# A change to a kernel

A Trainium2 kernel in raw Bass. Each change is traced through the code before it is run; then its result is given, and at the end why.

## The inputs

From the reference program:

~~~python
D_MODEL = 1024
BATCH = 1
SEQ = 1024
DEPTH = 1
DEC_BATCH = 8
DEC_SEQ = 8
PAST_LEN = 256
PAGE_SIZE = 128
CONV_WIDTH = D_MODEL // 2
SB_HEADS = 8
SB_HEAD_DIM = 64
SB_WIDTH = SB_HEADS * SB_HEAD_DIM
KSIZE = 3
D_FF = 2816
PLE_DIM = 256
Q_BLOCK = 128
EPS = 1e-6
SB_BIAS_INIT = -6.0
IN_SIZES = [CONV_WIDTH] * 3 + [SB_WIDTH] * 3 + [D_MODEL] * 2
N_IN = sum(IN_SIZES)
IN_SPLITS = np.cumsum(IN_SIZES)[:-1].tolist()
kernel_name = "gated_shortconv_stickbreaking_convffn_decode_step"
_drawn_inputs = setup_inputs
def setup_inputs(seed: int = 0) -> dict:
    key = jax.random.key(seed)
    ks = iter(jax.random.split(key, 40))
    f32 = jnp.float32
    n_pages = PAST_LEN // PAGE_SIZE
    n_used = DEC_BATCH * n_pages
    n_pool = n_used + n_used // 4
    def nrm(shape, scale=1.0):
        return jax.random.normal(next(ks), shape, f32) * scale
    def gain(shape):
        return 1.0 + 0.05 * jax.random.normal(next(ks), shape, f32)
    x_prompt = nrm((BATCH, SEQ, D_MODEL))
    x_sample = nrm((DEC_BATCH, DEC_SEQ, D_MODEL))
    cache_k = nrm((DEPTH, n_pool, PAGE_SIZE, SB_HEADS, SB_HEAD_DIM))
    cache_v = nrm((DEPTH, n_pool, PAGE_SIZE, SB_HEADS, SB_HEAD_DIM))
    state_conv = nrm((DEPTH, DEC_BATCH, KSIZE - 1, CONV_WIDTH))
    state_ffn_conv = nrm((DEPTH, DEC_BATCH, KSIZE - 1, 2 * D_FF))
    page_table = jax.random.permutation(next(ks), n_pool)[:n_used].reshape(DEC_BATCH, n_pages).astype(jnp.int32)
    p_prompt = nrm((DEPTH, BATCH, SEQ, PLE_DIM))
    p_sample = nrm((DEPTH, DEC_BATCH, DEC_SEQ, PLE_DIM))
    return {
        "x_prompt": x_prompt, "x_sample": x_sample,
        "cache_k": cache_k, "cache_v": cache_v,
        "state_conv": state_conv, "state_ffn_conv": state_ffn_conv,
        "page_table": page_table, "p_prompt": p_prompt, "p_sample": p_sample,
        "g_pre_mix": gain((DEPTH, D_MODEL)),
        "w_in": nrm((DEPTH, D_MODEL, N_IN), D_MODEL ** -0.5),
        "w_conv_a": nrm((DEPTH, KSIZE, CONV_WIDTH), KSIZE ** -0.5),
        "w_a": nrm((DEPTH, CONV_WIDTH, D_MODEL), CONV_WIDTH ** -0.5),
        "w_b": nrm((DEPTH, SB_WIDTH, D_MODEL), SB_WIDTH ** -0.5),
        "sb_bias": SB_BIAS_INIT + nrm((DEPTH, SB_HEADS), 0.1),
        "w_o": nrm((DEPTH, D_MODEL, D_MODEL), D_MODEL ** -0.5),
        "g_post_mix": gain((DEPTH, D_MODEL)),
        "g_pre_ffn": gain((DEPTH, D_MODEL)),
        "w_up": nrm((DEPTH, D_MODEL, 2 * D_FF), D_MODEL ** -0.5),
        "w_conv_f": nrm((DEPTH, KSIZE, 2 * D_FF), KSIZE ** -0.5),
        "b_conv_f": nrm((DEPTH, 2 * D_FF), 0.01),
        "w_down": nrm((DEPTH, D_FF, D_MODEL), D_FF ** -0.5),
        "g_post_ffn": gain((DEPTH, D_MODEL)),
        "w_ple": nrm((DEPTH, PLE_DIM, D_MODEL), PLE_DIM ** -0.5),
        "g_ple_gate": gain((DEPTH, D_MODEL)),
        "w_ple_gate": nrm((DEPTH, D_MODEL, D_MODEL), D_MODEL ** -0.5),
        "g_post_ple": gain((DEPTH, D_MODEL)),
    }
def setup_inputs(seed=0):
    import zlib
    import numpy as np
    out = dict(_drawn_inputs(seed))
    spreads = {}
    factors = {'sb_bias': 8.0, 'b_conv_f': 7.739, 'g_ple_gate': 5.719}
    for name, (base, spread) in spreads.items():
        noise = np.random.default_rng([zlib.crc32(name.encode()), seed]).standard_normal(out[name].shape)
        drawn = base * np.exp(spread * noise) if base else spread * noise
        out[name] = __import__('jax').numpy.asarray(drawn.astype(out[name].dtype))
    for name, factor in factors.items():
        out[name] = (out[name] * factor).astype(out[name].dtype)
    return out
~~~

## The kernel

This version passes the check below. Parts that the changes do not touch are left out, as marked.

~~~python
from contextlib import ExitStack, contextmanager
import concourse.bass as bass
from concourse import mybir
F32 = mybir.dt.float32
F32R = mybir.dt.float32r
I32 = mybir.dt.int32
ALU = mybir.AluOpType
ACT = mybir.ActivationFunctionType
ds = bass.ds
P = 128
D = 1024
KD = D // P
# ... lines 13 to 15 left out
TOK = SEQ + NS
GROUPS = [(0, 384), (384, 384), (768, 320)]
NG = 3
BLK = SEQ // P
CW = 512
NC4 = CW // P
# ... lines 22 to 30 left out
GAINS = ["g_pre_mix", "g_post_mix", "g_pre_ffn", "g_post_ffn", "g_ple_gate", "g_post_ple"]
STEPS = [(h, qh, kb) for h in range(2) for qh in range(2) for kb in range(4 * qh + 3, -1, -1)]
# ... lines 33 to 43 left out
def step_shape(s):
    if s == SAMPLE:
        return 0, 384, True, True, True
    h, qh, kb = STEPS[s]
    q0 = max(kb * P, qh * 512)
# ... lines 49 to 55 stand in the diff
        n += gap + k
        ends.append(n)
# ... lines 58 to 63 stand in the diff
    def __init__(self):
        self.base, self.turn = 0, None
    def at(self, d=0):
        v = self.base + d
        return v if self.turn is None else v + self.turn
    def step(self, k=1):
        self.base += k
        return self.at()
# ... lines 72 to 74 left out
        before = {c: c.base for c in adds}
# ... lines 76 to 82 left out
        c.base = before[c] + n * per
def build(nc, inp, out, gate_spill):
    with ExitStack() as ctx:
# ... lines 86 to 89 left out
        def at(name, shape, offset, dt=F32):
            size = 4
            for x in shape[1:]:
                size *= x
            assert BASE + offset + size <= TOP, (name, offset + size)
            return nc.alloc_sbuf_tensor_at(name, shape, dt, offset=BASE + offset)
# ... lines 96 to 131 left out
        ident = a.take("ident", [P, P])
        ones = a.take("ones", [P, P])
# ... lines 134 to 139 left out
        gains = a.take("gains", [P, 6 * KD])
        bias = a.take("bias", [P, 8])
# ... lines 142 to 146 left out
        ss = a.take("ss", [P, TOK])
# ... lines 148 to 153 left out
        gnat = a.take("gnat", [6 * KD, P])
        brow = a.take("brow", [1, 8])
# ... lines 156 to 188 left out
        a = Region(NORM + 2 * TOK * 4, RTOP)
        pl, ph = a.take("pl", [P, 2, TOK], F32R), a.take("ph", [P, 2, TOK], F32R)
        def f(t):
# ... lines 192 to 197 stand in the diff
        x_in = [sem(f"x_in{g}") for g in range(NG)]
        const_in = sem("const_in")
# ... lines 200 to 213 left out
        g_ss = sem("g_ss")
# ... lines 215 to 220 left out
        a_sq = sem("a_sq")
# ... lines 222 to 231 left out
        d_unit = sem("d_unit")
        d_r = sem("d_r")
        d_ms = sem("d_ms")
# ... lines 235 to 240 left out
        d_xlo = sem("d_xlo")
# ... lines 242 to 247 left out
        p_unit = sem("p_unit")
        p_m = sem("p_m")
        p_sum = sem("p_sum")
# ... lines 251 to 286 left out
        def part(t, g):
            o, w = GROUPS[g]
            return t[..., o:o + w]
# ... lines 290 to 299 left out
        def _(sp):
            def hold(sem_, value):
                sp.wait_ge(sem_, value)
                sp.sem_inc(sp_held, 1)
            job = Count()
            def load(parts):
                if job.base >= 2:
                    hold(d_lo, job.at(-1))
                s = job.base % 2
                for dst, src in parts(raw[s]):
                    sp.dma_start(dst, src).then_inc(raw_in[s], 16)
                job.step()
            def tall(w, col):
                def parts(r):
                    r = r[:, :].rearrange("p (k n) -> p k n", n=P)
                    return [(r[:, 4 * i:4 * i + 4, :], w[:, 4 * i:4 * i + 4, ds(col, P)]) for i in range(2)]
                return parts
# ... lines 317 to 319 left out
                    return [(r[:, i:i + 1, :], w[:, ds(k + i, 1), col:col + 512]) for i in range(2)]
                return parts
# ... lines 322 to 338 stand in the diff
            miscn.base = 2
            def rows_in(c):
                sp.dma_start(cwr[0:2 * NB, :], st_c[:, ds(c * P, P)]).then_inc(cwr_in, 16)
                sp.dma_start(cwr[2 * NB:2 * NB + 3, :], wc[:, ds(c * P, P)]).then_inc(cwr_in, 16)
            def cached(c, q, dst, src, done):
                for i in range(4):
                    e = 4 * q + i
                    pg, b = 1 - e // NB, e % NB
                    page = sp.value_load(pgt[0:1, b * PAGES + pg:b * PAGES + pg + 1], min_val=0, max_val=NPOOL - 1)
                    sp.dma_start(dst(q, i), src[ds(page, 1), :, ds(c * P, P)].rearrange("o p d -> p (o d)")).then_inc(done, 16)
# ... lines 349 to 352 left out
            def gate_out(c, n, back=0):
                half, sub = (n - 6) // 2, (n - 6) % 2
                for g in range(NG):
                    o, w = GROUPS[g]
                    hold(d_unit, unitn.at(3 * n + g + 1 - back))
# ... lines 358 to 364 stand in the diff
                keys(c, 2)
                load(in_job(c, 3))
                hold(p_m, miscn.at(3))
                keys(c, 3)
                for n in range(4, NIN):
                    load(in_job(c, n))
# ... lines 371 to 376 left out
                    if n == 7 and not last:
                        hold(p_m, miscn.at(11))
# ... lines 379 to 381 left out
                if not last:
                    load(in_job(c + 1, 0))
                    gate_out(c, NIN - 2)
                    load(in_job(c + 1, 1))
# ... lines 386 to 388 left out
                unitn.step(3 * NIN)
# ... lines 390 to 412 left out
            def gates(m, s):
                for h in range(2):
                    sp.dma_start(gat[2 * s + h][:, :], gate_spill[ds(h * KD + m, 1), :, :].rearrange("o p t -> p (o t)")).then_inc(gat_in[s], 16)
# ... lines 416 to 427 left out
            sp.dma_start(xn2[:, :, :], xp).then_inc(x2_in, 16)
            sp.dma_start(xn2s[:, :], xsm).then_inc(x2_in, 16)
# ... lines 430 to 432 left out
            def up_rows(t, misc):
                if misc is not None:
                    hold(p_m, misc)
                for h in range(2):
                    col = ds(t * P + h * FF, P)
                    sp.dma_start(fr[0:16, h, :], st_f[:, col]).then_inc(cwr_in, 16)
                    sp.dma_start(fr[16:19, h, :], wf[:, col]).then_inc(cwr_in, 16)
                    sp.dma_start(fr[19:20, h, :], inp["b_conv_f"][:, col]).then_inc(cwr_in, 16)
# ... lines 441 to 460 left out
            sp.dma_start(pn[:, 0:BLK, :], pp).then_inc(p_in, 16)
            sp.dma_start(pn[0:NS, BLK, :], psm).then_inc(p_in, 16)
# ... lines 463 to 476 left out
        def _(pool):
# ... lines 478 to 503 left out
            sqn = Count()
            def fold(gain):
# ... lines 506 to 510 left out
                else:
                    r = raw[s][:, :].rearrange("p (k n) -> p k n", n=P)
                    gv = gains[:, gain * KD:(gain + 1) * KD].unsqueeze(2).to_broadcast([P, KD, P])
                    g.tensor_tensor(r, r, gv, ALU.mult).then_inc(g_fold, 1)
                job.step()
            def add_square(gr):
                k = sqn.base
                if k:
                    pool.wait_ge(g_ss, gsn.at())
                gsn.step()
                pool.wait_ge(a_sq, sqn.step())
                w = GROUPS[gr][1]
                g.tensor_tensor(part(ss[:, :], gr), part(ss[:, :], gr), sq[k % 2][:, 0:w], ALU.add).then_inc(g_ss, 1)
# ... lines 524 to 536 stand in the diff
            for n in range(NIN - 2):
                fold(0)
            with loop(pool, 4, {job: 2, rawn[0]: 32, rawn[1]: 32}):
# ... lines 540 to 544 left out
            clear_sums()
            with loop(pool, 3, {job: 2, rawn[0]: 32, rawn[1]: 32, sqn: 6, gsn: 6}):
                for s in range(2):
                    for gr in range(NG):
                        add_square(gr)
                    fold(None)
            for s in range(2):
                for gr in range(NG):
                    add_square(gr)
# ... lines 554 to 563 left out
            pool.wait_ge(a_sq, sqn.at())
# ... lines 565 to 579 left out
            pool.wait_ge(p_unit, ENDS[LAST_UP])
# ... lines 581 to 594 left out
            for i, (gr, k) in enumerate(order):
                low(gr, k)
                sqn.step()
# ... lines 598 to 600 left out
            clear_sums()
            with loop(pool, 3, {job: 2, rawn[0]: 32, rawn[1]: 32, sqn: 6, gsn: 6}):
                for s in range(2):
                    fold(4)
                    for gr in range(NG):
                        add_square(gr)
            for s in range(2):
                for gr in range(NG):
                    add_square(gr)
# ... lines 610 to 612 left out
        @block.scalar
        def _(act):
            s_ = nc.scalar
# ... lines 616 to 621 stand in the diff
                act.wait_ge(a_self, me.step())
            fld = Count()
            def ends(j):
                if fld.turn is None:
                    return ENDS[j]
                n, per = turn_jobs
                return ENDS[j + n] - per + fld.turn
            def whi():
                s = job.base % 2
                act.wait_ge(g_fold, job.at(1))
                if job.base >= 2:
                    act.wait_ge(p_unit, ends(job.base - 2))
                s_.activation(wh[s][:, :], raw[s][:, :], ACT.Copy).then_inc(a_hi, 1)
                job.step()
            pmn = Count()
            def evac(ops, done=None):
                b = mb_[mis.base % 2]
                mis.step()
                if done is None:
                    act.wait_ge(p_m, pmn.step())
                else:
                    act.wait_ge(p_av, done)
                for i, (dst, src) in enumerate(ops(b)):
                    ins = s_.activation(dst, src, ACT.Copy)
# ... lines 646 to 653 stand in the diff
            def square_summed(src, gr, i):
                if i == 0:
                    act.wait_ge(g_ss, gsn.at())
                if i >= 2:
                    act.wait_ge(p_sum, smn.at(i - 1))
                k = sqn.base
                sqn.step()
                s_.activation(sq[k % 2][:, 0:GROUPS[gr][1]], src, ACT.Square).then_inc(a_sq, 1)
            def rsqrt(summed=False):
                for gr in range(NG):
                    if summed:
                        act.wait_ge(d_ms, msn.step())
                    else:
                        act.wait_ge(d_unit, unit.step())
                    then(s_.activation(part(rt[:, :], gr), part(ms[:, :], gr), ACT.Ln))
                    s_.activation(part(rt[:, :], gr), part(rt[:, :], gr), ACT.Exp, scale=-0.5).then_inc(a_rt, 1)
# ... lines 670 to 685 stand in the diff
                evac(lambda b: [(cwt[:, :], b[:, 0:19])])
                whi()
                evac(lambda b: [(pkT[:, 0:512], b[:, :])])
                whi()
                for q in range(1, 4):
                    evac(lambda b: [(pkT[:, q * 512:(q + 1) * 512], b[:, :])])
                whi()
                def natural(kind, g):
# ... lines 694 to 705 left out
                    evac(ops)
                    act.wait_ge(a_m, mis.at())
# ... lines 708 to 719 left out
                for n in range(SLOTS):
# ... lines 721 to 737 left out
                    if n < NSTEP:
# ... lines 739 to 746 left out
                        s_.activation(t, t, ACT.Ln, bias=1.0).then_inc(a_ln, 1)
# ... lines 748 to 751 left out
                    if n >= 3 and step_shape(n - 3)[4]:
# ... lines 753 to 761 left out
                        else:
                            h, qh, _ = STEPS[s]
# ... lines 764 to 773 left out
                act.wait_ge(a_m, mis.at())
                act.dma_start(cp_o[:, ds(c * P, P)], sot[0:2, 0, :]).then_inc(so_out, 16)
                evac(lambda b: [(sot[:, 1, :], b[0:2 * NB, 0:P])])
                act.wait_ge(a_m, mis.at())
# ... lines 778 to 785 left out
            act.wait_ge(p_unit, ENDS[39])
            act.wait_ge(d_unit, ENDS[39])
# ... lines 788 to 798 left out
            def merge_hi(m):
                for gr in range(NG):
                    act.wait_ge(d_x, mrg.step())
                    s_.activation(part(bh[:, ds(m, 1), :].rearrange("p o t -> p (o t)"), gr), ma[gr][:, 0:GROUPS[gr][1]],
# ... lines 803 to 805 left out
            with loop(act, 4, {fld: 12, job: 2, mrg: 6, xhn: 6, gn[0]: 32, gn[1]: 32}) as t:
                for s in range(2):
                    whi()
# ... lines 809 to 812 left out
            def squares(m):
                for gr in range(NG):
# ... lines 815 to 820 stand in the diff
                for s in range(2):
                    whi()
                    squares(t * 2 + s)
                fld.step(6)
            rsqrt()
            dxn = Count()
            dxn.base = 8 * NG
            def update(done, n):
                for gr in range(NG):
                    for k in range(KD):
# ... lines 831 to 833 left out
                        square_summed(part(y[:, k, :], gr), gr, gr * KD + k)
                smn.step(24)
            update(d_unit, unit)
            rsqrt(True)
            cgn, acn = Count(), Count()
            def rows(pr):
                evac(lambda b: [(fw[pr][:, :, :], b[:, 0:40].rearrange("p (h n) -> p h n", h=2))])
# ... lines 841 to 847 left out
            def states(t):
                act.wait_ge(so_out, soo.at())
                evac(lambda b: [(fsot[:, :, :], b[0:18, 0:2 * P].rearrange("r (h n) -> r h n", h=2))])
                act.wait_ge(a_m, mis.at())
# ... lines 852 to 855 left out
            def ffn(t, first):
# ... lines 857 to 862 left out
                if not first:
                    whi()
                    whi()
                    act.wait_ge(p_unit, unit.at(30))
# ... lines 867 to 884 left out
            act.wait_ge(p_sum, smn.at())
            u0 = unit.base
            def squares_of(m):
                for gr in range(NG):
                    act.wait_ge(d_unit, u0 + NG * m + gr + 1)
# ... lines 890 to 895 left out
            for i in range(2 * NG):
                act.wait_ge(p_unit, unit.step())
                gr, k = i // 2, i % 2
                s_.activation(part(ph[:, k, :], gr), ub[(unit.base - 1) % 3][:, 0:GROUPS[gr][1]], ACT.Copy).then_inc(a_xhi, 1)
# ... lines 900 to 913 left out
            def gate(m):
                for gr in range(NG):
                    act.wait_ge(d_unit, unit.step())
# ... lines 917 to 920 left out
            act.wait_ge(p_sum, smn.at())
# ... lines 922 to 933 left out
            for i in range(NG * KD):
# ... lines 935 to 937 left out
                act.wait_ge(p_unit, unit.step())
                b = ub[(unit.base - 1) % 3][:, 0:384].rearrange("p (b n) -> p b n", n=P)
# ... lines 940 to 952 left out
        def _(dve):
# ... lines 954 to 959 left out
            def wlo():
                s = job.base % 2
                dve.wait_ge(a_hi, job.step())
                v.tensor_tensor(wl[s][:, :], raw[s][:, :], f(wh[s][:, :]), ALU.subtract).then_inc(d_lo, 1)
# ... lines 964 to 970 stand in the diff
                else:
                    dve.wait_ge(p_sum, summed + KD * (gr + 1))
                    v.tensor_scalar(part(ms[:, :], gr), banks[3 + gr][:, 0:GROUPS[gr][1]], 1.0 / D, EPS, ALU.mult, ALU.add).then_inc(d_ms, 1)
                    msn.step()
            def newton(gr, summed=None):
                if summed is None:
                    dve.wait_ge(d_unit, unit.at())
                else:
                    dve.wait_ge(d_ms, msn.at())
                dve.wait_ge(a_rt, rtn.step())
                r0, m, r = (part(x[:, :], gr) for x in (rt, ms, rs))
                t = tmp[gr % 2][:, 0:GROUPS[gr][1]]
# ... lines 983 to 985 left out
            def rstat(summed=None):
                for gr in range(NG):
                    mean(gr, summed)
                for gr in range(NG):
                    newton(gr, summed)
                dve.wait_ge(d_r, rtn.at())
            dve.wait_ge(g_const, 2)
# ... lines 993 to 1005 stand in the diff
                v.tensor_tensor(dst, b, part(rs[:, :], gr), ALU.mult).then_inc(d_unit, 1)
            def conv(src, dsts, w, bcol, done):
                views = [(lambda j: src[:, j:j + SEQ], dsts[0]),
                         (lambda j: src[:, US:UW].rearrange("p (b t) -> p b t", t=NT + 2)[:, :, j:j + NT], dsts[1])]
                for j in range(3):
                    for i, (xv, d) in enumerate(views):
                        if j == 0 and bcol is None:
                            ins = v.tensor_scalar(d, xv(0), w[0], None, ALU.mult)
                        elif j == 0:
# ... lines 1015 to 1019 left out
                        elif i == 1:
# ... lines 1021 to 1024 left out
            def pair(c):
                v.tensor_copy(bias2[:, 0:2], bias[:, ds(c * 2, 2)])
                then(v.tensor_scalar(bias2[:, 2:4], bias[:, ds(c * 2, 2)], 1 / SCALE, None, ALU.mult))
# ... lines 1028 to 1034 left out
                dve.wait_ge(d_unit, unit.at())
# ... lines 1036 to 1043 left out
                dve.wait_ge(p_m, pm.at(5))
# ... lines 1045 to 1048 left out
                dve.wait_ge(a_m, mis.at(1))
                v.tensor_copy(us[:, :, 0:2], cwt[:, 0:16].rearrange("p (b t) -> p b t", t=2))
                taps = []
                def fill(i):
# ... lines 1053 to 1058 left out
                    if kind == 0:
                        for j, (d, cols) in enumerate(padded(uc, gr)):
                            ins = v.tensor_tensor(d, like(b[:, cols], d), like(part(rs[:, :], gr)[:, cols], d), ALU.mult)
                        ins.then_inc(d_unit, 1)
                    elif kind == 1:
                        scaled(tm1[:, 0:w], b, gr)
                        dve.wait_ge(d_unit, unit.at())
                        for d, cols in padded(uc, gr):
                            then(v.tensor_tensor(d, like(tm1[:, 0:w][:, cols], d), d, ALU.mult))
                        if gr == 2:
                            cc = cout[:, ds(c, 1), :].rearrange("p o t -> p (o t)")
                            wts = [cwt[:, 16 + j:17 + j] for j in range(3)]
                            dve.wait_ge(p_m, pm.at(0))
# ... lines 1072 to 1074 left out
                    elif kind == 2:
                        scaled(tm1[:, 0:w], b, gr)
                        dve.wait_ge(d_unit, unit.at())
# ... lines 1078 to 1123 left out
            for src, hi, lo in ((cout, ch, cl), (oT, oh, ol)):
                for k in range(NC4):
                    dve.wait_ge(a_xhi, xhn.step())
                    v.tensor_tensor(lo[:, k, :], src[:, k, :], f(hi[:, k, :]), ALU.subtract).then_inc(d_xlo, 1)
            sg, mg = Count(), Count()
            def merge(m, s):
# ... lines 1130 to 1132 left out
                for gr in range(NG):
                    b = bank(gr)
                    v.tensor_tensor(ma[gr][:, 0:GROUPS[gr][1]], b, part(gat[2 * s][:, :], gr), ALU.mult).then_inc(d_unit, 1)
                dve.wait_ge(a_sig, sg.at(2))
                sg.step(2)
                for gr in range(NG):
                    w = GROUPS[gr][1]
                    b = bank(gr)
                    v.tensor_tensor(mb[gr][:, 0:w], b, part(gat[2 * s + 1][:, :], gr), ALU.mult).then_inc(d_unit, 1)
                    dve.wait_ge(d_unit, unit.at())
                    v.tensor_tensor(ma[gr][:, 0:w], ma[gr][:, 0:w], mb[gr][:, 0:w], ALU.add).then_inc(d_x, 1)
                for gr in range(NG):
                    dve.wait_ge(a_xhi, xhn.step())
                    hi = part(bh[:, ds(m, 1), :].rearrange("p o t -> p (o t)"), gr)
                    lo = part(bl[:, ds(m, 1), :].rearrange("p o t -> p (o t)"), gr)
                    v.tensor_tensor(lo, ma[gr][:, 0:GROUPS[gr][1]], f(hi), ALU.subtract).then_inc(d_mrg, 1)
# ... lines 1149 to 1152 left out
            def plain(m):
                for gr in range(NG):
                    b = bank(gr)
                    v.tensor_copy(part(y[:, ds(m, 1), :].rearrange("p o t -> p (o t)"), gr), b).then_inc(d_unit, 1)
# ... lines 1157 to 1161 left out
            def normed(gain, gr, k):
                yy = part(y[:, k, :], gr)
                col = gain * KD + k
                v.scalar_tensor_tensor(out=yy, in0=yy, scalar=gains[:, col:col + 1], in1=part(rs[:, :], gr),
# ... lines 1166 to 1183 left out
                dve.wait_ge(d_t, tn.at(0 if i == len(order) else -1))
            def add_turned(gr, k):
                yy = part(y[:, k, :], gr)
# ... lines 1187 to 1193 stand in the diff
            pmf = Count()
            pmf.base = 2 + NC4 * PM_ITER
            fln, gln, acn = Count(), Count(), Count()
            dve.wait_ge(g_acc0, 1)
            def states_in(pr, back):
                dve.wait_ge(a_m, mf.at(back))
                for h, u in enumerate((ug, uv)):
# ... lines 1201 to 1203 left out
            def into(u):
                for gr in range(NG):
# ... lines 1206 to 1208 left out
                    ins.then_inc(d_unit, 1)
                dve.wait_ge(d_unit, unit.at())
# ... lines 1211 to 1218 left out
            def states_out(back):
                dve.wait_ge(p_m, pmf.at(back))
# ... lines 1221 to 1229 left out
            def act_lo(k):
                dve.wait_ge(a_xhi, xhn.step())
                v.tensor_tensor(fl[:, k, :], cg[:, :], f(fh[:, k, :]), ALU.subtract).then_inc(d_xlo, 1)
            def down_unit(m, gr):
                b = bank(gr)
                yy = part(y[:, m, :], gr)
                v.tensor_tensor(yy, yy, b, ALU.add).then_inc(d_unit, 1)
# ... lines 1237 to 1274 left out
            for half in range(2):
                wlo()
# ... lines 1277 to 1281 left out
            for i in range(6):
# ... lines 1283 to 1285 left out
                v.tensor_tensor(part(pl[:, k, :], gr), b, part(f(ph[:, k, :]), gr), ALU.subtract).then_inc(d_unit, 1)
# ... lines 1287 to 1291 left out
            for m in range(KD):
                if m % 4 == 0:
                    wlo()
                for gr in range(NG):
                    if m >= KD // 2:
                        next(res)
# ... lines 1298 to 1304 stand in the diff
                for gr in range(NG):
                    w = GROUPS[gr][1]
# ... lines 1307 to 1311 left out
            with loop(dve, 3, {job: 2, unit: 6, sgn: 6}) as t:
                for s in range(2):
                    wlo()
                    gate(t * 2 + s)
            wlo()
# ... lines 1317 to 1325 left out
            for _ in residual(5, low_added, add_high):
                pass
        @block.tensor
        def _(pe):
            t_ = nc.tensor
# ... lines 1331 to 1340 stand in the diff
                for i, (h, l, xhi, xlo) in enumerate(terms):
                    t_.matmul(b, h, xhi, start=(i == 0), stop=False)
                    t_.matmul(b, h, xlo, start=False, stop=False)
                    ins = t_.matmul(b, l, xhi, start=False, stop=(i == n - 1))
                ins.then_inc(p_unit, 1)
# ... lines 1346 to 1348 left out
            def tall(s, k):
                return wh[s][:, k * P:(k + 1) * P], wl[s][:, k * P:(k + 1) * P]
            def tile(gr, s, hi, lo, ks=range(KD), k0=0):
                products(gr, [(*tall(s, k), part(hi[:, k - k0, :], gr), part(lo[:, k - k0, :], gr)) for k in ks])
# ... lines 1353 to 1361 stand in the diff
                pe.wait_ge(a_sq, sqn.step())
                t_.matmul(banks[3 + gr][:, 0:GROUPS[gr][1]], ones[:, :], sq[j % 2][:, 0:GROUPS[gr][1]],
                          start=(k == 0), stop=(k == KD - 1), skip_group_check=True).then_inc(p_sum, 1)
            def misc():
                pe.wait_ge(a_m, mis.at(-1))
                b = mb_[mis.base % 2]
# ... lines 1368 to 1377 stand in the diff
                b = free_bank()
                for j, bl_ in enumerate(group_blocks(gr)):
                    if bl_ < BLK:
                        ins = turned(b[:, j * P:(j + 1) * P], nat[:, bl_, k * P:(k + 1) * P])
# ... lines 1382 to 1393 stand in the diff
                u0 = unit.base
                b = misc()
                pe.wait_ge(cwr_in, cwn.step(32))
                pe.sem_inc(pe_held, 1)
                turned(b[:, 0:19], cwr[:, :], 19).then_inc(p_m, 1)
                def past(q):
# ... lines 1400 to 1403 left out
                    ins.then_inc(p_m, 1)
                def new_rows(src, u, gr):
                    pe.wait_ge(d_unit, unit.at(u + gr + 1 - (unit.base - u0)))
                    b = misc()
                    for j, bl_ in enumerate(group_blocks(gr)):
                        w = block_rows(bl_)
                        ins = turned(b[0:w, j * P:(j + 1) * P], src[:, bl_ * P:bl_ * P + w])
                    ins.then_inc(p_m, 1)
# ... lines 1412 to 1425 left out
                def scores(s):
                    o, w, dg, first, last = step_shape(s)
# ... lines 1428 to 1448 left out
                def within(s):
                    o, w, dg, first, last = step_shape(s)
# ... lines 1451 to 1453 left out
                    if s < SAMPLE:
                        both(pb_[:, o:o + w], tri, s, 0, w, first).then_inc(p_tri, 1)
# ... lines 1456 to 1462 left out
                def rest(s):
                    o, w, dg, first, last = step_shape(s)
                    pe.wait_ge(d_sub, att.at(s + 1))
                    both(pb_[:, o:o + w], comp, s, 0, w, False).then_inc(p_comp, 1)
                def values(s):
                    o, w, dg, first, last = step_shape(s)
# ... lines 1469 to 1483 left out
                def piece(i, k):
# ... lines 1485 to 1493 left out
                    if k == KD - 1:
                        ins.then_inc(p_unit, 1)
# ... lines 1496 to 1512 left out
                turned(misc()[0:2, 0:P], so[:, 0:2]).then_inc(p_m, 1)
                turned(misc()[0:2 * NB, 0:P], so[:, 2:18]).then_inc(p_m, 1)
            with loop(pe, NC4, {job: NIN, unit: 3 * NIN, mis: M_ITER, att: NSTEP, cmp: len(COMPS), cwn: 32,
                                pkn[0]: 128, pkn[1]: 128, pvn: 256, son: 1, qn: 1}):
                pair()
# ... lines 1518 to 1527 stand in the diff
                for s in range(2):
                    branches(s)
            pe.wait_ge(d_mrg, 8 * NG)
            with loop(pe, 4, {job: 2, unit: 6}):
                for s in range(2):
                    begin_job()
# ... lines 1534 to 1540 stand in the diff
            for i in range(NG * KD + 2):
                if i < NG * KD:
                    x_turned(i // KD, i % KD, xn2, xn2s)
                if i >= 2:
                    summed(i - 2)
            xlo = Count()
            xlo.base = 2 * NC4
# ... lines 1548 to 1553 left out
            def rows_turned():
# ... lines 1555 to 1559 left out
                ins.then_inc(p_m, 1)
            def states_turned():
# ... lines 1562 to 1565 left out
                ins.then_inc(p_m, 1)
# ... lines 1567 to 1576 left out
            def ffn(first):
                up(not first, first)
                if not first:
                    pe.wait_ge(d_xlo, xlo.at())
# ... lines 1581 to 1588 left out
            pe.wait_ge(d_xlo, xlo.at())
# ... lines 1590 to 1595 left out
            pe.wait_ge(d_unit, unit.at())
            ssn.step(24)
            sqn.base += KD * NG
            for half in range(2):
                begin_job()
                if half:
                    stat()
                for m in range(4):
                    for gr in range(NG):
                        products(gr, [(wh[half][:, k * 512 + m * P:k * 512 + (m + 1) * P], wl[half][:, k * 512 + m * P:k * 512 + (m + 1) * P],
                                       part(ph[:, k, :], gr), part(pl[:, k, :], gr)) for k in range(2)])
                        if half and NG * m + gr >= 2:
                            summed(NG * m + gr - 2)
            for i in range(NG * KD // 2 - 2, NG * KD):
                summed(i)
            pe.wait_ge(g_lo, 2 * KD * NG)
            with loop(pe, 4, {job: 2, unit: 6}):
                for s in range(2):
                    begin_job()
# ... lines 1615 to 1621 stand in the diff
                for k in range(KD):
                    i = gr * KD + k
                    if i >= 3:
                        pe.wait_ge(a_nat, i - 2)
                        b = ub[unit.base % 3]
                        unit.step()
                    else:
                        b = free_bank()
                    pe.wait_ge(d_x, dx + i + 1)
                    for j, bl_ in enumerate(group_blocks(gr)):
                        w = block_rows(bl_)
                        ins = turned(b[0:w, j * P:(j + 1) * P], y[:, k, bl_ * P:bl_ * P + w])
                    ins.then_inc(p_unit, 1)
# ... lines 1635 to 1637 left out
_INS = ["x_prompt", "x_sample", "cache_k", "cache_v", "state_conv", "state_ffn_conv", "page_table", "p_prompt",
        "p_sample", "g_pre_mix", "w_in", "w_conv_a", "w_a", "w_b", "sb_bias", "w_o", "g_post_mix", "g_pre_ffn",
# ... lines 1640 to 1645 left out
def kernel(**inputs):
# ... lines 1647 to 1650 left out
    arrays, inp, out = {}, {}, {}
    for name in _INS:
        arrays[f"in_{name}"] = np.ascontiguousarray(inputs[name])
        inp[name] = nc.dram_tensor(f"in_{name}", arrays[f"in_{name}"].shape, mybir.dt.from_np(arrays[f"in_{name}"].dtype),
# ... lines 1655 to 1661 left out
~~~

## The check

Each version is built for the chip and then run in the instruction-level simulator with its race detector on. The run must end, and the outputs must be finite and agree with the reference within bounds. A version can fail by a data race, a semaphore race, a deadlock, NaN or inf, wrong values, a read of memory that it has not written, or a refusal by the build. The simulator fills memory that was never written with NaN and refuses most reads of bytes that still belong to an earlier tile.

## Change 1, to the kernel above

~~~diff
--- before.py
+++ after.py
@@ -49,7 +49,7 @@
     return q0 - qh * 512, qh * 512 + 512 - q0, kb >= 4 * qh, kb == 4 * qh + 3, kb == 0
 COMPS = [s for s in range(NSTEP) if not step_shape(s)[4]]
 def job_ends():
-    n, ends = 27, []
+    n, ends = KD * NG, []
     for units in ([3] * 40 + [6] * 8 + [3] * 8 + [(27, 3)] + [3] * 3 + [3, 3, 12, 12, 3, 3] * 10 + [12] * 2
                   + [(6, 12), (3, 12)] + [3] * 8):
         gap, k = units if isinstance(units, tuple) else (0, units)
@@ -58,6 +58,7 @@
     return ends
 ENDS = job_ends()
 LAST_UP = NC4 * 10 + 8 + 8 + 4 + 60 - 1
+WIDE0, WIDE1 = ENDS[NC4 * 10 + 16] - 3, ENDS[LAST_UP + 2]
 XHI1 = 2 * NC4 + KD * NG
 XHI2 = XHI1 + KD * NG + NFF + 2 * NG
 class Count:
@@ -192,6 +193,8 @@
             return t.bitcast(F32)
         banks = [nc.alloc_psum_tensor(f"bank{i}", [P, 512], F32) for i in range(8)]
         ub = banks[0:3]
+        def unit_bank(u):
+            return banks[(u - WIDE0) % 6] if WIDE0 <= u < WIDE1 else ub[u % 3]
         sb_ = banks[3:5]
         pb_ = banks[5]
         mb_ = banks[6:8]
@@ -322,17 +325,17 @@
             def in_job(c, n):
                 start, stride = IN_COLS[n]
                 return tall(w_in, c * stride + start)
-            for i, n in enumerate(GAINS):
-                sp.dma_start(gnat[i * KD:(i + 1) * KD, :], inp[n].rearrange("l (k p) -> (l k) p", p=P)).then_inc(const_in, 16)
-            sp.dma_start(brow[:, :], inp["sb_bias"]).then_inc(const_in, 16)
             for g in range(NG):
                 bs = [b for b in group_blocks(g) if b < BLK]
                 sp.dma_start(xn[:, bs[0]:bs[-1] + 1, :], xp[:, bs[0]:bs[-1] + 1, :]).then_inc(x_in[g], 16)
                 if g == NG - 1:
                     sp.dma_start(xn[0:NS, BLK, :], xsm).then_inc(x_in[g], 16)
                 if g == 0:
+                    for i, n in enumerate(GAINS):
+                        sp.dma_start(gnat[i * KD:(i + 1) * KD, :], inp[n].rearrange("l (k p) -> (l k) p", p=P)).then_inc(const_in, 16)
+                    sp.dma_start(brow[:, :], inp["sb_bias"]).then_inc(const_in, 16)
                     load(in_job(0, 0))
-                    load(in_job(0, 1))
+            load(in_job(0, 1))
             sp.dma_start(pgt[:, :], inp["page_table"].rearrange("b g -> (b g)").rearrange("(o n) -> o n", o=1)).then_inc(page_in, 16)
             hold(page_in, 16)
             miscn, avn = Count(), Count()
@@ -358,7 +361,7 @@
                     sp.dma_start(gate_spill[ds(half * KD + sub + 2 * c, 1), :, o:o + w].rearrange("o p t -> p (o t)"),
                                  stg[g][:, 0:w]).then_inc(stg_out[g], 16)
             unitn = Count()
-            unitn.base = 27
+            unitn.base = KD * NG
             def pair(c, last):
                 load(in_job(c, 2))
                 hold(p_m, miscn.at(2))
@@ -524,13 +527,13 @@
             def clear_sums():
                 then(g.memset(ss[:, :], 0.0))
             gsn = Count()
-            clear_sums()
+            for _ in range(2):
+                g.memset(ss[:, :], 0.0).then_inc(g_ss, 1)
+                pool.wait_ge(g_ss, gsn.step())
             pool.wait_ge(a_m, 1)
             fold(0)
             fold(0)
-            for gr in range(NG):
-                for k in range(KD):
-                    add_square(gr)
+            sqn.step(KD * NG)
             with loop(pool, NC4 - 1, {job: NIN, rawn[0]: 16 * NIN, rawn[1]: 16 * NIN}):
                 for n in range(NIN):
                     fold(0)
@@ -616,6 +619,7 @@
             me = Count()
             job, unit, sqn, mis, rtn = Count(), Count(), Count(), Count(), Count()
             gsn, smn, msn = Count(), Count(), Count()
+            gsn.base = 2
             xhn = Count()
             def then(ins):
                 ins.then_inc(a_self, 1)
@@ -646,8 +650,7 @@
                 ins.then_inc(a_m, 1)
             def square(src, gr):
                 k = sqn.base
-                if gsn.base >= 2:
-                    act.wait_ge(g_ss, gsn.at(-1))
+                act.wait_ge(g_ss, gsn.at(-1))
                 gsn.step()
                 sqn.step()
                 s_.activation(sq[k % 2][:, 0:GROUPS[gr][1]], src, ACT.Square).then_inc(a_sq, 1)
@@ -670,16 +673,19 @@
             def tables(name):
                 s_.preload_act_table_set(name)
             tables("natural_log_exp_and_others")
-            evac(lambda b: [(gains[:, :], b[:, 0:6 * KD])])
-            evac(lambda b: [(bias[:, :], b[:, 0:8])])
-            whi()
             for gr in range(NG):
                 for k in range(KD):
                     act.wait_ge(p_unit, unit.step())
                     b = ub[(unit.base - 1) % 3][:, 0:GROUPS[gr][1]]
                     s_.activation(part(xh[:, k, :], gr), b, ACT.Copy)
-                    square(b, gr)
-            rsqrt()
+                    square_summed(b, gr, gr * KD + k)
+                if gr == 0:
+                    evac(lambda b: [(gains[:, :], b[:, 0:6 * KD])])
+                    evac(lambda b: [(bias[:, :], b[:, 0:8])])
+                if gr == 1:
+                    whi()
+            smn.step(KD * NG)
+            rsqrt(True)
             stn = [Count() for _ in range(NG)]
             vno, soo, att = Count(), Count(), Count()
             def pair(c, it):
@@ -815,6 +821,7 @@
                     act.wait_ge(d_unit, unit.step())
                     square(part(y[:, ds(m, 1), :].rearrange("p o t -> p (o t)"), gr), gr)
             tables("natural_log_exp_and_others")
+            act.wait_ge(p_sum, smn.at())
             act.wait_ge(d_mrg, 8 * NG)
             turn_jobs = (2, 6)
             with loop(act, 4, {fld: 6, job: 2, unit: 6, sqn: 6, gsn: 6}) as t:
@@ -964,7 +971,7 @@
             def bank(gr):
                 u = unit.base
                 dve.wait_ge(p_unit, unit.step())
-                return ub[u % 3][:, 0:GROUPS[gr][1]]
+                return unit_bank(u)[:, 0:GROUPS[gr][1]]
             def mean(gr, summed=None):
                 if summed is None:
                     v.tensor_scalar(part(ms[:, :], gr), bank(gr), 1.0 / D, EPS, ALU.mult, ALU.add).then_inc(d_unit, 1)
@@ -993,13 +1000,13 @@
             v.tensor_copy(tri[:, :], trif[:, :])
             v.tensor_copy(comp[:, :], compf[:, :])
             v.tensor_copy(full[:, :], ones[:, :]).then_inc(d_const, 1)
-            wlo()
             for gr in range(NG):
                 for k in range(KD):
                     b = bank(gr)
                     dve.wait_ge(a_sq, unit.at())
                     v.tensor_tensor(part(xl[:, k, :], gr), b, part(f(xh[:, k, :]), gr), ALU.subtract).then_inc(d_unit, 1)
-            rstat()
+            wlo()
+            rstat(0)
             pm, mis, att, stn, son = Count(), Count(), Count(), [Count() for _ in range(NG)], Count()
             cmp = Count()
             def scaled(dst, b, gr):
@@ -1187,7 +1194,7 @@
                 v.tensor_tensor(yy, yy, bank(gr), ALU.add).then_inc(d_unit, 1)
             for _ in residual(1, last_normed, add_turned):
                 pass
-            rstat(0)
+            rstat(KD * NG)
             xhn.base += KD * NG
             mf = Count()
             mf.base = 2 + NC4 * M_ITER
@@ -1298,7 +1305,7 @@
                     v.tensor_copy(part(ple[:, m, :], gr), bank(gr)).then_inc(d_unit, 1)
             for _ in res:
                 pass
-            rstat(24)
+            rstat(2 * KD * NG)
             en, sgn = Count(), Count()
             sgn.base = 16
             def gate(m):
@@ -1331,10 +1338,18 @@
             job, unit, mis, att, cmp = Count(), Count(), Count(), Count(), Count()
             def free_bank():
                 u = unit.base
-                if u >= 3:
+                if WIDE0 <= u < WIDE0 + 6:
+                    pe.wait_ge(d_unit, WIDE0)
+                    if u == WIDE0 + 3:
+                        pe.wait_ge(d_ms, 2 * NG)
+                elif WIDE0 <= u < WIDE1:
+                    pe.wait_ge(d_unit, unit.at(-5))
+                elif WIDE1 <= u < WIDE1 + 3:
+                    pe.wait_ge(d_unit, WIDE1)
+                elif u >= 3:
                     pe.wait_ge(d_unit, unit.at(-2))
                 unit.step()
-                return ub[u % 3]
+                return unit_bank(u)
             def products(gr, terms, last_of_job=False):
                 b = free_bank()[:, 0:GROUPS[gr][1]]
                 n = len(terms)
@@ -1353,9 +1368,10 @@
             def stat():
                 for gr in range(NG):
                     b = free_bank()[:, 0:GROUPS[gr][1]]
-                    pe.wait_ge(g_ss, ssn.base - (8 * (NG - 1 - gr) if ssg[0] else 0))
+                    pe.wait_ge(g_ss, ssn.base)
                     t_.matmul(b, ones[:, :], part(ss[:, :], gr), start=True, stop=True).then_inc(p_unit, 1)
-            ssn, ssg, sqn = Count(), [True], Count()
+            ssn, sqn = Count(), Count()
+            ssn.base = 2
             def summed(i):
                 gr, k = i // KD, i % KD
                 j = sqn.base
@@ -1368,10 +1384,6 @@
                 mis.step()
                 return b
             pe.wait_ge(g_const, 2)
-            pe.wait_ge(const_in, 16 * 7)
-            t_.transpose(mb_[0][:, 0:6 * KD], gnat[:, :], ident[0:6 * KD, 0:6 * KD]).then_inc(p_m, 1)
-            t_.matmul(mb_[1][:, 0:8], ones[0:1, :], brow[:, :], start=True, stop=True).then_inc(p_m, 1)
-            mis.base = 2
             def turned(b, src, rows=P):
                 return t_.transpose(b, src, ident[0:rows, 0:rows])
             def x_turned(gr, k, nat, smp):
@@ -1382,12 +1394,19 @@
                     else:
                         ins = turned(b[:, j * P:j * P + NS], smp[:, k * P:(k + 1) * P], NS)
                 ins.then_inc(p_unit, 1)
-            for gr in range(NG):
-                pe.wait_ge(x_in[gr], 32 if gr == 2 else 16)
-                for k in range(KD):
+            for i in range(NG * KD + 2):
+                gr, k = i // KD, i % KD
+                if i < NG * KD:
+                    if k == 0:
+                        pe.wait_ge(x_in[gr], 32 if gr == 2 else 16)
                     x_turned(gr, k, xn, xn[0:NS, BLK, :])
-            ssn.step(24)
-            stat()
+                if i >= 2:
+                    summed(i - 2)
+                if i == KD:
+                    pe.wait_ge(const_in, 16 * 7)
+                    t_.transpose(mb_[0][:, 0:6 * KD], gnat[:, :], ident[0:6 * KD, 0:6 * KD]).then_inc(p_m, 1)
+                    t_.matmul(mb_[1][:, 0:8], ones[0:1, :], brow[:, :], start=True, stop=True).then_inc(p_m, 1)
+                    mis.base = 2
             pe.wait_ge(d_const, 1)
             cwn, pkn, pvn, son, qn = Count(), [Count(), Count()], Count(), Count(), Count()
             def pair():
@@ -1518,10 +1537,21 @@
             def branches(s, first=False):
                 begin_job()
                 for i, (hi, lo) in enumerate(((ch, cl), (oh, ol))):
-                    if first:
-                        pe.wait_ge(d_xlo, NC4 * (i + 1))
-                    for gr in range(NG):
-                        tile(gr, s, hi, lo, range(NC4 * i, NC4 * (i + 1)), NC4 * i)
+                    if not first:
+                        for gr in range(NG):
+                            tile(gr, s, hi, lo, range(NC4 * i, NC4 * (i + 1)), NC4 * i)
+                        continue
+                    bs = [free_bank()[:, 0:GROUPS[gr][1]] for gr in range(NG)]
+                    for k in range(NC4):
+                        h, l = tall(s, NC4 * i + k)
+                        pe.wait_ge(d_xlo, NC4 * i + k + 1)
+                        for gr, b in enumerate(bs):
+                            xhi, xlo = part(hi[:, k, :], gr), part(lo[:, k, :], gr)
+                            t_.matmul(b, h, xhi, start=(k == 0), stop=False, skip_group_check=True)
+                            t_.matmul(b, h, xlo, start=False, stop=False, skip_group_check=True)
+                            ins = t_.matmul(b, l, xhi, start=False, stop=(k == NC4 - 1), skip_group_check=True)
+                            if k == NC4 - 1:
+                                ins.then_inc(p_unit, 1)
             branches(0, True)
             branches(1)
             with loop(pe, 3, {job: 2, unit: 12}):
@@ -1534,7 +1564,6 @@
                     for gr in range(NG):
                         tile(gr, s, bh, bl)
             ssn.step(24)
-            ssg[0] = False
             stat()
             sqn.base = 2 * KD * NG
             pe.wait_ge(x2_in, 32)
@@ -1615,7 +1644,6 @@
                     for gr in range(NG):
                         tile(gr, s, bh, bl)
             ssn.step(24)
-            ssg[0] = False
             stat()
             dx = 2 * KD * NG
             for gr in range(NG):
~~~

### Trace

**Step 1. The diff in order.**
- `job_ends` starts at `KD * NG` = 24 instead of 27, so every `ENDS` value drops by 3.
- `WIDE0`, `WIDE1` and `unit_bank` are new. Units in that window rotate over banks 0..5.
- SP moves the seven constant DMAs behind `x_in[0]`, and `load(in_job(0, 1))` behind all x loads. `unitn.base` is 24.
- Pool replaces the first clear by two memsets counted on `g_ss`, and skips the 24 first adds.
- ACT starts `gsn.base` at 2, uses `square_summed` in the x phase, moves the evacuations and `whi`, uses `rsqrt(True)`, and adds a `p_sum` wait.
- DVE: `bank` uses `unit_bank`, `wlo` moves after the x units, and the `rstat` arguments become 0, 24 and 48.
- PE: `free_bank`, `stat`, the `ssn` base, the x loop interleaved with `summed`, and `branches(0, True)` running k outermost.

**Step 2. Unit numbering.** Is any count off by the three removed stat units? PE issues 24 `x_turned` units and no `stat`. DVE steps `unit` 24 times and `rstat(0)` takes the `summed` branch, which steps only `msn`. ACT steps 24 times and `rsqrt(True)` steps `msn`. SP has 24. All agree. 27 and 24 are both 0 mod 3, so every `ub[u % 3]` is unchanged.

**Step 3. The window.** ENDS[39] = 24 + 120 = 144. Adding 48 gives 192 and adding 24 gives 216. Job 56 has gap 27 and 3 units, so ENDS[56] = 246 and WIDE0 = 243. PE reaches the first up job after 216 + 3 (stat) + 24 (`x_turned`) = 243, which matches. LAST_UP = 119. ENDS[119] = 243 + 12 + 360 = 615, and ENDS[121] = 639 = WIDE1. `[3,3,12,12,3,3]` sums to 36 per turn, a multiple of 6, so a bank fixed at tracing is right on every turn. 243 and 639 are multiples of 3.

**Step 4. Bank reuse at the window.**
- Units 243..248 wait `d_unit >= 243`, so banks 0..2 have been read.
- Unit 246 takes bank 3 and first waits `d_ms >= 6`. The first `rstat` gives 3 and the second 6, so banks 3..5 have been read by `mean`.
- Could that wait deadlock? All 24 `summed` calls are issued before unit 243, and DVE runs `rstat(KD * NG)` before it consumes unit 243. It does not.
- Unit 249 waits `unit.at(-5)` = 244, so unit 243, the previous holder of bank 0, is read. A middle unit u waits u-5, which frees u-6.
- Units 639..641 wait 639, and unit 642 waits 640, which frees unit 639 in bank 0.

The four up jobs before the ten-turn body hold 12 units, so the first-six branch lies outside it by the schedule in `job_ends`.

**Step 5. Other readers of those banks.** ACT reads `ub[(unit.base - 1) % 3]` for the six units after WIDE1, where `unit_bank` also gives `ub`. Misc uses banks 6 and 7. The third `summed` writes banks 3..5 only after `pe.wait_ge(d_unit, unit.at())`, past 639. The body lines of `into` are left out; `bank` itself is printed and agrees with PE.

**Step 6. The x phase, by hand.** `x_turned(i)` waits `d_unit >= i-2`. DVE unit i-3 needs `a_sq >= i-2`, which is ACT square i-3.
- `summed(0)` is issued at i = 2 and waits `a_sq >= 1`.
- ACT square 2 waits `p_sum >= 1`, which is `summed(0)`, so sq[0] is free. Square 12 waits `p_sum >= 11`.
- The last, square 23, waits 22. `summed(21)` is issued at i = 23 after `x_turned(23)` and needs `a_sq >= 22` only.

No cycle is formed. Square 0 waits `g_ss >= 2`, which Pool's two memsets give without any input. Bank 3 + gr gets `start` only at k = 0. DVE reads bank 3 after `p_sum >= 8`, when PE writes banks 4 or 5, so no bank conflict arises.

**Step 7. The moved constants.** ACT asks for p_m 1 and 2 after square 7. PE issues them at i = 8, after `x_turned(8)` (d_unit 6, x_in[1]) and `summed(6)` (a_sq 7). SP queues everything without a hold, since `job.base` is below 2. `const_in` needs 112 = 7·16, the full count of all seven DMAs. `evac` takes mb_[0] then mb_[1], as PE wrote them, and `mis.base = 2` follows. Pool's fold waits `a_m` 1 (the gains). ACT's `whi` after gr 1 waits `g_fold` 1, which depends on that and on the raw load only. No loop.

**Step 8. First projection.** Does unit 24 read `xl` too early, its bank wait now being `d_unit >= 22`? Group 0 needs 8, and unit 25 needs 16 and waits 23. Unit 26 reads group 2, needs 24, and waits 24. It is covered. DVE's `wlo` also comes after all 24 subtractions. Attention reuses banks 3..5 with operands scaled by `rs`, which DVE forms after the means.

**Step 9. Squares through Pool.** ACT's added `act.wait_ge(p_sum, smn.at())` is 24, so both sq buffers are free before square 24.
- Pool add 24 waits `g_ss` 2 and `a_sq` 25, and gives `g_ss` 3.
- Square 24 waits 1, square 25 waits 2, and square 26 waits 3, which is add 24.
- The last add gives 26, and `stat` waits 2 + 24 = 26. The later stats wait 50 and 74 on the same pattern.

PE's `sqn` ends the x phase at 24 and is set to 48 before the second series, after squares 24..47. `square_summed` then waits `g_ss` 26 at i = 0 and `p_sum` 25 at i = 2. DVE's offsets 24 and 48 match.

**Step 10. Statistics.** `mean` raises `d_ms` to 3 and ACT waits 1, 2, 3. `newton` waits 3 and `a_rt`. The second round gives 4..6. The line creating DVE's `msn` is left out, so its place cannot be checked.

**Step 11. `branches(0, True)`.** Units 144..146 take banks 0..2 at once. They need `d_unit` 142..144, all pair units. Each k waits `d_xlo` k+1, and DVE writes `lo` in exactly that order. For i = 1 the three bank waits are 145..147. DVE frees them in the first loop of `merge`, which needs only the i = 0 units, after eight `lo` writes that do not need PE. `start` and `stop` are per bank, and `p_unit` rises in the order gr 0, 1, 2. `tall(s, 4i + k)` and `hi[:, k, :]` equal the old operands. Three open groups sit in separate banks, so the zero-region rule of the Trainium skill (PSUM) is kept.

**Step 12. Weighing.** No printed line gives a fault. The riskiest new access is PE's first write of bank 3 inside the FFN window, closed by `pe.wait_ge(d_ms, 2 * NG)`. What remains is in left-out lines: where DVE's `msn` is created, and whether FFN transposes relied on the older, tighter bank wait. The forecast is that the version passes.

Verdict before the run: it passes the check (chance of passing: 85 in 100).

### Result

The version passed the check.

## Why change 1 passed

A near version failed with a data race:

~~~text
RaceCondition: Single-core race (core 0)
WRITE(sq1_90) without proper synchronization with prior op READ(sq1_90) which is Pool instruction #65, but this WRITE is only synchronized with Pool instructions through #64.
Prior Instruction I-2105 :  PL TensorTensor wait:S[a_sq]>=R[Pool_tmp_2102] out=[dt.float32@ss_88_set+768:[[1088, 128], [1, 320]]] in=[dt.float32@ss_88_set+768:[[1088, 128], [1, 320]], dt.float32@sq1_90_set:[[384, 128], [1, 320]]] op=AluOpType.add  update:S[g_ss]++1
[cut]
~~~

From that version to this one:

~~~diff
--- before.py
+++ after.py
@@ -528,5 +528,7 @@
                 then(g.memset(ss[:, :], 0.0))
             gsn = Count()
-            clear_sums()
+            for _ in range(2):
+                g.memset(ss[:, :], 0.0).then_inc(g_ss, 1)
+                pool.wait_ge(g_ss, gsn.step())
             pool.wait_ge(a_m, 1)
             fold(0)
@@ -618,4 +620,5 @@
             job, unit, sqn, mis, rtn = Count(), Count(), Count(), Count(), Count()
             gsn, smn, msn = Count(), Count(), Count()
+            gsn.base = 2
             xhn = Count()
             def then(ins):
@@ -648,11 +651,10 @@
             def square(src, gr):
                 k = sqn.base
-                if gsn.base >= 2:
-                    act.wait_ge(g_ss, gsn.at(-1))
+                act.wait_ge(g_ss, gsn.at(-1))
                 gsn.step()
                 sqn.step()
                 s_.activation(sq[k % 2][:, 0:GROUPS[gr][1]], src, ACT.Square).then_inc(a_sq, 1)
             def square_summed(src, gr, i):
-                if i == 0 and gsn.base:
+                if i == 0:
                     act.wait_ge(g_ss, gsn.at())
                 if i >= 2:
@@ -1370,4 +1372,5 @@
                     t_.matmul(b, ones[:, :], part(ss[:, :], gr), start=True, stop=True).then_inc(p_unit, 1)
             ssn, sqn = Count(), Count()
+            ssn.base = 2
             def summed(i):
                 gr, k = i // KD, i % KD
~~~

The easiest place to break was the reuse of the two `sq` buffers in ACT's `with loop(act, 4, {fld: 6, job: 2, unit: 6, sqn: 6, gsn: 6})`. The x phase now uses `square_summed`, which never steps `gsn`, so without a new base the count enters this loop at 0 instead of 24.

The near version still had `if gsn.base >= 2:`. That Python test looks at `base`, not at the turn, while the body is traced once. The squares at base 0 and 1 therefore got no `g_ss` wait on any of the four turns. The message shows the result: Pool's add reads `sq1` over 320 columns into `ss` + 768 (group 2), and `sq1` is written again without synchronization with that read. The writer is not printed. It is likely the second turn's square 31 (group 1), against add 29.

Here the wait is unconditional. Two memsets bring `g_ss` to 2, and `gsn.base = 2` keeps the first threshold at 1. Square 24+j waits for j+1, which means j-1 adds are done, so the add two squares back has read the buffer. Square 31 waits for 8, which covers add 29. `ssn.base = 2` moves PE's first `stat` to 26, after all 24 adds. The rule comes from the code and the message.

On a chip. No chip run of this version is shown, and a pass in the simulator leaves that open.

The trace in hindsight. The forecast was right. Step 9 decided it: waits of 1, 2, 3, a last add at 26, and `stat` at 26 all recount. For the waits of the squares, though, step 9 counted only the first three, all on the first turn. It did not ask how a wait chosen while tracing behaves on a later turn, nor did it name the removed guard `if gsn.base >= 2:`, which is where the near version failed. Step 12 ranked bank 3 in the FFN window as the riskiest access instead. The pass settles, for the simulator, the doubts of steps 10 and 12: DVE's `msn` and the FFN transposes under the longer bank window. Steps 5 and 10 rested partly on left-out lines (`into`, the creation of `msn`).

To carry over. When a change stops an earlier phase from advancing a counter, look for Python conditions on that counter inside a loop body traced once: a wait skipped for the first trip is skipped on every trip. If the count is rebased, check that real increments and every waiter's base move with it.
